# A change to a kernel

A Trainium2 kernel in raw Bass. Each change is traced through the code before it is run; then its result is given, and at the end why.

## The inputs

From the reference program:

~~~python
D_MODEL = 1024
BATCH = 1
SEQ = 256
DEPTH = 1
CONV_A_WIDTH = 512
CONV_A_K = 3
DN_HEADS = 8
DN_DK = 128
DN_DV = 128
DN_CONV_K = 5
CHUNK = 64
DN_QK = DN_HEADS * DN_DK
DN_VW = DN_HEADS * DN_DV
N_BRANCH = 2
D_FF = 2816
N_MOD = 9
EPS = 1e-6
SPLIT_SIZES = (
    CONV_A_WIDTH,
    CONV_A_WIDTH,
    CONV_A_WIDTH,
    2 * DN_QK + DN_VW,
    DN_VW,
    4 * DN_HEADS,
    N_BRANCH * D_MODEL,
)
IN_COLS = sum(SPLIT_SIZES)
SPLIT_OFFSETS = tuple(int(v) for v in np.cumsum(SPLIT_SIZES)[:-1])
DEPTH_2 = 2
N_MIXERS = 2
N_ATTN_LAYERS = (DEPTH_2 + 1) // 2
N_MLSTM_LAYERS = DEPTH_2 // 2
DA_HEADS = 8
DA_HEAD_DIM = 64
DA_V_DIM = 2 * DA_HEAD_DIM
DA_PROJ = 3 * DA_HEADS * 2 * DA_HEAD_DIM
Q_BLOCK = 128
REL_BUCKETS = 32
REL_MAX_DIST = 128
ML_HEADS = 4
ML_V_DIM = D_MODEL // ML_HEADS
ML_QK_DIM = ML_V_DIM // 2
ML_CHUNK = 64
CONV_WIDTH = 4
ML_QK_WIDTH = 2 * ML_HEADS * ML_QK_DIM
ML_V_WIDTH = ML_HEADS * ML_V_DIM
D_FF_2 = 4 * D_MODEL
_drawn_inputs = setup_inputs
def setup_inputs(seed=0):
    out = dict(first_inputs(seed))
    for name, value in second_inputs(seed + 1).items():
        if name != "x":
            out[name + "_2"] = value
    return out
def setup_inputs(seed=0):
    import zlib
    import numpy as np
    out = dict(_drawn_inputs(seed))
    spreads = {}
    factors = {'norm_ffn1': 4.169,
     'dn_norm': 8.0,
     'norm_ffn2': 7.014,
     'attn_lambda_q1_2': 8.0,
     'mlstm_norm_2': 2.844,
     'mlstm_b_i_2': 64.0,
     'mlstm_conv_b_2': 33.446,
     'mlstm_head_norm_2': 3.848}
    for name, (base, spread) in spreads.items():
        noise = np.random.default_rng([zlib.crc32(name.encode()), seed]).standard_normal(out[name].shape)
        drawn = base * np.exp(spread * noise) if base else spread * noise
        out[name] = __import__('jax').numpy.asarray(drawn.astype(out[name].dtype))
    for name, factor in factors.items():
        out[name] = (out[name] * factor).astype(out[name].dtype)
    return out
~~~

## The kernel

This version passes the check below. Parts that the changes do not touch are left out, as marked.

~~~python
from contextlib import ExitStack
import concourse.bass as bass
import numpy as np
from concourse import mybir
F32 = mybir.dt.float32
F32R = mybir.dt.float32r
ALU = mybir.AluOpType
ACT = mybir.ActivationFunctionType
AX = mybir.AxisListType
P = 128
S = 256
D = 1024
KD = D // P
FF = 2816
KF = FF // P
NMOD = 9
# ... lines 17 to 19 left out
CH = 64
# ... lines 21 to 33 left out
B_ADA, CONV_A = 128, 200
# ... lines 35 to 37 left out
def constants():
    r = np.arange(P)
    half, loc = r // CH, r % CH
# ... lines 41 to 46 left out
    i = np.arange(CH)
    def compact(m):
        return np.stack([m[t, half[t] * CH + i] for t in range(P)])
    parts = {
        "ident": np.eye(P), "ones": np.ones((P, P)), "m01": m01, "m23": m23, "block": same,
# ... lines 52 to 78 left out
    after = np.where(k[None, :] >= q[:, None], 0.0, NEG)
# ... lines 80 to 91 left out
    def link(self, instruction):
        instruction.then_inc(self.sem, 1)
        self.n += 1
        self.engine.wait_ge(self.sem, self.n)
# ... lines 96 to 101 left out
class Plan:
# ... lines 103 to 132 left out
    def ada(self, p, late=True, halves=(0, 1)):
# ... lines 134 to 138 left out
        if p not in BY_VECTOR:
            self.group("ada", p)
    def bank(self, *key):
        return self.sums[key]
# ... lines 143 to 229 left out
BY_VECTOR = (4, 5, 6, 7, 8, 17)
# ... lines 231 to 259 left out
def build(nc, A, out):
# ... lines 261 to 269 left out
    with ctx:
# ... lines 271 to 288 left out
        prm = sm("prm", [P, 3 * P])
        modc = sm("modc", [P, NMOD * KD])
# ... lines 291 to 309 left out
        def cs(name):
            a, n = C_at[name]
            return cst[:, a:a + n]
# ... lines 313 to 332 left out
        decb = at("decb", [P, 4, HG, CH], F32, dl + 8 * KB)
        dec = at("dec", [P, 4, HG, CH], F32, dl + 12 * KB)
        st = at("st", [P, 2, HG, P], F32, dl + 8 * KB)
        bmat = at("bmat", [P, 4, HG, CH], F32, dl + 16 * KB)
        tmpc = at("tmpc", [P, 4, HG, CH], F32, dl + 20 * KB)
        oacc = at("oacc", [P, 2, HG, P], F32, dl + 20 * KB)
        pcs = at("pcs", [P, 4, HG, CH], F32, dl + 24 * KB)
# ... lines 340 to 343 left out
        amat = at("amat", [P, 4, HG, CH], F32, dl + 28 * KB)
        osq = at("osq", [P, 2, HG, P], F32, dl + 28 * KB)
        tmat = at("tmat", [P, 4, HG, CH], F32, dl + 32 * KB)
# ... lines 347 to 350 left out
        attm = at("attm", [P, 4, HG, CH], F32, 88 * KB)
# ... lines 352 to 389 left out
        def row_at(p):
            return arow[4 if p == 13 else p % 2 + (2 if p in (14, 15) else 0)]
# ... lines 392 to 395 left out
        def bank(i):
            return ps[i][:, :]
# ... lines 398 to 405 left out
        bank_free = {b: s(f"bank_free{b}") for b in (0, 1, 5, 6, 10, 13)}
# ... lines 407 to 420 left out
        def chunk(ap, c):
            o = (0, 2, 3, 1)[c] * CH
            return ap[:, o:o + CH]
        PAIR = [0, 1, 1, 0]
        SIDES = (slice(0, CH), slice(CH, P))
# ... lines 426 to 453 left out
        def mod_at(i):
            return modc[:, i * KD:(i + 1) * KD]
        def gain_at(name):
# ... lines 457 to 459 left out
            return prm[:, o:o + KD]
# ... lines 461 to 465 left out
        def _(sp):
            def load(i):
                kind, n = plan.loads[i]
                r = i % SLOTS
                if i >= SLOTS:
                    before, m = plan.loads[i - SLOTS]
                    if before == "ada":
                        p, a = divmod(m, 2)
                        if p in BY_VECTOR:
                            sp.wait_ge(s("row_sums"), 2 * BY_VECTOR.index(p) + a + 1)
# ... lines 476 to 498 left out
                    sp.dma_start(cst[:, 512:], A["consts"][:, 512:]).then_inc(s("consts_rest"), 16)
                if i == 16:
                    wba_in = A["w_in"][0].rearrange("(k p) n -> p k n", p=P)[:, :, 5632:5664]
                    sp.dma_start(wba, wba_in).then_inc(s("wba_in"), 16)
                if 17 <= i < 21:
                    j, n = i - 17, ("a_log_fwd", "a_log_bwd", "dt_bias_fwd", "dt_bias_bwd")[i - 17]
                    sp.dma_start(abc[:, j, :], A[n].broadcast_to([P, HD])).then_inc(s("abc_in"), 16)
                if 21 <= i < 25:
                    j, n = i - 21, ("q1", "q2", "k1", "k2")[i - 21]
                    sp.dma_start(lamv[:, j, :], A[f"attn_lambda_{n}_2"].broadcast_to([P, 64])).then_inc(s("small_in"), 16)
                if 25 <= i < 27:
                    sp.dma_start(bif[:, i - 25:i - 24], A[("mlstm_b_i_2", "mlstm_b_f_2")[i - 25]].rearrange("a h -> h a"))\
                        .then_inc(s("small_in"), 16)
                if i == 27:
                    sp.dma_start(wg2, A["mlstm_w_in_2"][0].rearrange("(k p) n -> p k n", p=P)[:, :, 3072:3080])\
                        .then_inc(s("small_in"), 16)
                if i == cst2_after:
                    sp.dma_start(cst2, A["consts2"][:, 384:]).then_inc(s("consts2_in"), 16)
            for t in range(2):
                sp.wait_ge(s(f"y_ready{t}"), 2)
                cols = slice(t * 512, t * 512 + 512)
                sp.dma_start(out[0].rearrange("(t p) d -> p t d", p=P)[:, :, cols], y_tm[:, :, cols])\
                    .then_inc(s(f"stored{t}"), 16)
            for t in range(2):
                sp.wait_ge(s(f"stored{t}"), 16)
        @block.gpsimd
        def _(pool):
            pool.memset(cpad, 0.0).then_inc(s("cpad_zero"), 1)
            for n in range(LAST + 1):
                for h in ((0, 1) if by_pool(n) else (1,)):
                    src, k = raw_half(n, h)
                    half = (2 * n + h) % HALVES
                    pool.wait_ge(hi_ready, 2 * n + h + 1)
                    for kt in range(k):
                        pool.tensor_tensor(w_lo[half][:, kt, :], src[:, kt, :], w_hi[half][:, kt, :].bitcast(F32),
                                           ALU.subtract).then_inc(low_ready(n, h)[0], 1)
        @block.tensor
        def _(pe):
            def open_bank(*key):
                b, before = plan.bank(*key)
                if before:
                    pe.wait_ge(bank_free[b], before)
                for other, n in plan.shared.get(key, ()):
                    pe.wait_ge(bank_free[other], n)
                return b
            def ada_sums(p, halves=(0, 1)):
                b = open_bank("ada", p) if 0 in halves else plan.bank("ada", p)[0]
                for a in halves:
                    r = arrived(pe, ("ada", 2 * p + a))
                    for k in range(4):
                        mm = pe.matmul(bank(b)[32 * k:32 * k + 32, :], cpad[:, 4 * a + k, :], raw4[r][:, k, :],
                                       start=(a == 0), stop=(a == 1), skip_group_check=True)
                    mm.then_inc(s("ada_sums"), 1)
            def mod_sums(p):
                if p in BY_VECTOR:
                    pe.wait_ge(s("row_sums"), 2 * BY_VECTOR.index(p) + 2)
                else:
                    b, before = plan.bank("ada", p)
# ... lines 557 to 564 stand in the diff
                i = (2 * n + h) % HALVES
                sem, count = low_ready(n, h)
                ks = range(0, 4) if wide else kparts(nk)[h]
                if h == 0:
                    pe.wait_ge(sem, count)
                by_tile = ready and ready[2] == 1
                for m, kt in [(m, kt) for kt in ks for m in range(2)] if by_tile else [(m, kt) for m in range(2) for kt in ks]:
                    if m == 0 and h:
                        pe.wait_ge(sem, count - (ks.stop - 1 - kt))
                    if m == 0 and ready and kt % ready[2] == 0:
                        pe.wait_ge(ready[0], ready[1] + (k0 + kt) // ready[2] + 1)
                    x, y = (w[i][:, kt - ks.start, m * P:(m + 1) * P] for w in (w_hi, w_lo))
                    z = hl(k0 + kt)
                    if b >= 10:
                        o = bank(b - 10 + m)
                        pe.matmul(two(b - 10 + m), x, z, start=(first and kt == ks.start), stop=False,
                                  skip_group_check=True)
                        mm = pe.matmul(o[:, 0:S], y, z[:, 0, :], start=False, stop=(last and kt == ks.stop - 1),
                                       skip_group_check=True)
                        continue
                    for q, (a, c) in enumerate(((x, 0), (x, 1), (y, 0))):
                        mm = pe.matmul(bank(b)[:, m * S:(m + 1) * S], a, z[c] if type(z) is tuple else z[:, c, :],
                                       start=(first and m == 0 and kt == ks.start and q == 0),
                                       stop=(last and kt == ks.stop - 1 and q == 2), skip_group_check=True)
                mm.then_inc(halves_done, 1)
            U, MIDS = (lambda k: u_hl[:, k]), (lambda k: mid_hl[:, :, k])
            MH = lambda k: (m_hl[0][:, k, :], m_hl[1][:, k, :])
            def slab(key, group, hl, q=0, nq=1, ready=None):
                n = plan.slab[key]
                b = open_bank(*group) if q == 0 else plan.bank(*group)[0]
                half(n, 0, b, hl, q == 0, False, ready)
                half(n, 1, b, hl, False, q == nq - 1, ready)
            def u_ready(norm):
                return s("u_ready"), 8 * SPLIT.index(norm), 1
            def warm(n):
                for _ in range(n):
                    pe.matmul(bank(7), cs("ident"), cst[:, 0:512], start=True, stop=True, skip_group_check=True)
            def squares(norm, tiles=(0, 1, 6, 7)):
                v = NORMS.index(norm)
                if 0 in tiles:
                    pe.wait_ge(s("sum_ready"), v + 1)
                for k in (0, 1) if norm in LATE[:-1] else tiles:
                    if k == 6:
                        pe.wait_ge(s("sq_ready"), 4 * v + 4)
                    last = k == (1 if norm in LATE[:-1] else 7)
                    if norm == "final2":
                        for t in range(2):
                            mm = pe.matmul(bank(2)[:, t:t + 1], uf[:, k, t * P:(t + 1) * P], cs("ones")[:, 0:1],
                                           start=(k == 0 and t == 0), stop=last, skip_group_check=True)
                        continue
                    mm = pe.matmul(bank(2)[:, 0:S], cs("ones"), uf[:, k, :], start=(k == 0), stop=last,
                                   skip_group_check=True)
                    if norm == "attn":
                        mm = pe.matmul(bank(2)[:, S:2 * S], cs("ones"), sq2[0][:, k, :], start=False, stop=last,
                                       skip_group_check=True)
                if 6 in tiles:
                    mm.then_inc(s("ss_ready"), 1)
# ... lines 622 to 654 left out
            def turned_out(c):
                pe.wait_ge(s("hg_ready"), c + 1)
                for k in (2 * c, 2 * c + 1):
                    for t in range(2):
                        mm = pe.transpose(bank(3 + 2 * (k // 4) + t)[:, (k % 4) * P:(k % 4 + 1) * P],
                                          hg[:, k, t * P:(t + 1) * P], cs("ident"))
# ... lines 661 to 673 left out
            for k in range(KD):
                for t in range(2):
                    mm = pe.transpose(bank(3 + k // 2)[:, (k % 2) * S + t * P:(k % 2) * S + (t + 1) * P],
                                      x_tm[:, t, k * P:(k + 1) * P], cs("ident"))
# ... lines 678 to 682 left out
            for j, rows in enumerate((ROWS1, ROWS2, ROWS3)):
                mm = pe.transpose(bank(7)[:, j * P:j * P + rows], prow[0:rows, j, :], cs("ident")[0:rows, 0:rows])
# ... lines 685 to 714 left out
            def mixer():
# ... lines 716 to 727 left out
                for b, key in ((5, ("ada", 13)), (6, ("mod", 13))):
                    pe.wait_ge(bank_free[b], plan.bank(*key)[1] + 1)
# ... lines 730 to 739 left out
            def gates():
                pe.wait_ge(s("wba_in"), 16)
                pe.wait_ge(s("uf_full"), 1)
                for p in range(2):
                    for side, rows in enumerate(SIDES):
                        c = 3 - p if side else p
                        for kt in range(KD):
                            mm = pe.matmul(bank(3)[rows, 32 * p:32 * p + 32], uf[:, kt, c * CH:(c + 1) * CH],
                                           wba[:, kt, :], start=(kt == 0), stop=(kt == KD - 1))
                mm.then_inc(s("ba_ps"), 1)
            def gate_sums():
                pe.wait_ge(s("g_ready"), 1)
                pe.matmul(bank(4)[:, 0:16], cs("m01"), tk(TGN)[:, 0:16], start=True, stop=True)
                pe.matmul(bank(4)[:, 16:32], cs("m23"), tk(TGN)[:, 16:32], start=True, stop=True)
                for c, m in enumerate(("block", "lowones", "highones")):
                    mm = pe.matmul(bank(4)[:, 32 + 32 * c:64 + 32 * c], cs(m), tk(TGN), start=True, stop=True)
                mm.then_inc(s("g_ps"), 1)
            def spread(hh):
                pe.wait_ge(s("g_dp"), hh + 1)
                for j in range(2):
                    mm = pe.matmul(bank(2 + j), cs("block"), dec[:, 2 * j:2 * j + 2].rearrange("q n h c -> q (n h c)"),
                                   start=True, stop=True)
                mm.then_inc(s("g_pd"), 1)
            def delta(hh, fill):
                H = [hh * HG + h for h in range(HG)]
                idn = cs("ident")
                if hh:
                    follow.next("d_dp")
                pe.wait_ge(s("silu_done"), 4 + 6 * hh)
                for p in range(2):
                    for h in range(HG):
                        for side in range(2):
                            c = 3 - p if side else p
                            kc = chunk(qkv[:, HD + H[h], :], c)
                            o = (p * HG + h) * CH
                            pe.matmul(bank(6)[SIDES[side], o:o + CH], kc, kc, start=True, stop=True)
                            mm = pe.matmul(bank(7)[SIDES[side], o:o + CH], kc, chunk(qkv[:, H[h], :], c),
                                           start=True, stop=True)
                mm.then_inc(s("d_pd"), 1)
                def turned(b, base):
                    for p in range(2):
                        for h in range(HG):
                            mm = pe.transpose(bank(b + p)[:, h * P:(h + 1) * P], pslice(qkv[:, base + H[h], :], p), idn)
                        mm.then_inc(s("d_pa"), 1)
                turned(4, HD)
                fill("a1")
                follow.next("d_ap")
                pe.wait_ge(s("g_da"), hh + 1)
                for p in range(2):
                    for h in range(HG):
                        o = 8 + p * HG + h
                        mm = pe.matmul(bank(2)[:, o:o + 1], pslice(sqq[:, h, :], p), cs("ones")[:, 0:1],
                                       start=True, stop=True)
                mm.then_inc(s("d_pa"), 1)
                fill("a1b")
                fill("a2")
                def over(rows, n):
                    return rows if n < 2 else SIDES[1 - SIDES.index(rows)]
                def pieces(b, left, right, into, out_of):
                    for q in range(2):
                        for h in range(HG):
                            for rows in SIDES:
                                for j in range(2):
# ... lines 803 to 814 stand in the diff
                pieces(4, pcs, unit, stay, stay)
                fill("a5")
                follow.next("d_ap")
                pe.wait_ge(s("silu_done"), 6 + 6 * hh)
                turned(2, 2 * HD)
                follow.next("d_dp")
                for j in range(2):
                    follow.next("d_ap")
                for level in range(5):
                    if level:
                        for j in range(2):
                            follow.next("d_dp")
                    pieces(4, bmat, unit, over, stay)
                    if not level:
                        follow.next("d_dp")
                    pieces(6, amat, lambda rows, n, h: bmat[rows, n, h, :], over, stay)
                    fill(f"p{level}")
                    for j in range(2):
                        follow.next("d_ap")
                        follow.next("d_dp")
                    pieces(2, tmat, lambda rows, n, h: pcs[rows, n, h, :], stay, over)
                    fill(f"l{level}")
                for j in range(2):
                    follow.next("d_dp")
                for n in range(4):
                    p = PAIR[n]
                    fill(f"s{n}a")
                    if n:
                        for b, base in ((2, HD), (3, 0)):
                            follow.next("d_dp")
                            for h in range(HG):
                                for d in range(2):
                                    side = side_of(n, d)
                                    c = 3 - p if side else p
                                    mm = pe.matmul(bank(b)[SIDES[side], h * P:(h + 1) * P],
                                                   chunk(qkv[:, base + H[h], :], c), st[:, d, h, :],
                                                   start=True, stop=True)
                            mm.then_inc(s("d_pd" if b == 2 else "d_pa"), 1)
                    fill(f"s{n}b")
                    follow.next("d_dp")
                    for h in range(HG):
                        for rows in SIDES:
                            mm = pe.matmul(bank(4)[rows, h * P:(h + 1) * P], bmat[rows, n, h, :], rr[rows, h, :],
                                           start=True, stop=True)
                    mm.then_inc(s("d_pd"), 1)
                    fill(f"s{n}c")
                    follow.next("d_dp")
                    if n < 3:
                        for h in range(HG):
                            for d in range(2):
                                rows = SIDES[side_of(n, d)]
                                mm = pe.matmul(bank(6 + d)[:, h * P:(h + 1) * P], ktm[rows, p, h, :], vns[rows, h, :],
                                               start=True, stop=True)
                        mm.then_inc(s("d_pd"), 1)
                    follow.next("d_ap")
                    for h in range(HG):
                        for rows in SIDES:
# ... lines 872 to 883 left out
            def attention():
                def evicted(j):
                    b, before = plan.bank("aqkv", j)
                    pe.wait_ge(bank_free[b], before + 1)
# ... lines 888 to 897 left out
                def values(g):
# ... lines 899 to 901 left out
                    for t in range(2):
                        for i in range(2):
                            mm = pe.transpose(bank(4)[:, (2 * t + i) * P:(2 * t + i + 1) * P],
                                              qa[:, 16 + 2 * g + i, t * P:(t + 1) * P], cs("ident"))
                    mm.then_inc(s("a_vT"), 1)
                def turned(h):
# ... lines 908 to 910 left out
                    for j, o in enumerate((256, 0, 128)):
                        mm = pe.transpose(bank(6)[:, j * P:(j + 1) * P], aa[h % 2][:, o:o + P], cs("ident"))
# ... lines 913 to 927 left out
                def out_turned(part):
                    pe.wait_ge(s("a_on"), part + 1)
                    for h in range(4):
                        for t in range(2):
                            mm = pe.transpose(bank(OUT_BANKS[part][h // 2])[:, (h % 2) * S + t * P:(h % 2) * S + (t + 1) * P],
                                              otm[:, t, 4 * part + h, :], cs("ident"))
# ... lines 934 to 998 left out
            def mlstm():
# ... lines 1000 to 1006 left out
                def values(h):
                    b, before = plan.bank("mvo", h)
                    pe.wait_ge(bank_free[b], before + 1)
                    if h:
                        pe.wait_ge(s("m_v"), h)
                    for t in range(2):
                        for i in range(2):
                            mm = pe.transpose(bank(7)[:, (2 * t + i) * P:(2 * t + i + 1) * P],
                                              vo[:, 2 * h + i, t * P:(t + 1) * P], cs("ident"))
                    mm.then_inc(s("m_vT"), 1)
                def cols():
                    pe.wait_ge(s("m_m"), 1)
                    for t in range(2):
                        for i, r in enumerate((4, 7)):
                            o = 384 + 8 * t + 4 * i
                            mm = pe.transpose(bank(3)[:, o:o + 4], rows2[0:4, r, t * P:(t + 1) * P], cs("ident")[0:4, 0:4])
# ... lines 1023 to 1040 left out
                def product(h):
# ... lines 1042 to 1048 left out
                    for out_c, v_c in ((lambda t: num[:, t * S:(t + 1) * S], v),
                                       (lambda t: den[:, 400 + t:401 + t], [cs("ones")[:, 0:1]] * 2)):
# ... lines 1051 to 1054 left out
                def turned(h):
# ... lines 1056 to 1062 left out
                    for m in range(2):
                        for t in range(2):
                            mm = pe.transpose(bank(MT[h])[:, m * S + t * P:m * S + (t + 1) * P],
                                              ytm[h % 2][:, t, m * P:(m + 1) * P], cs("ident"))
# ... lines 1067 to 1125 left out
        def _(act):
# ... lines 1127 to 1149 left out
            def row_out(p):
# ... lines 1151 to 1154 left out
                act.copy(row_at(p), bank(b)).then_inc(bank_free[b], 1)
# ... lines 1156 to 1168 left out
            def shifted(name):
                first = 8 * SPLIT.index(name)
                shift = {"ffn1": 0, "mix": 3, "ffn2": 6}[name]
                for k in range(KD):
                    if name == "ffn1" and k % 4 == 0:
                        b, before = plan.bank("mod", k // 4)
                        act.wait_ge(bank_free[b], before + 1)
# ... lines 1176 to 1178 left out
            def fresh(name, key, c):
                b, before = plan.bank(*key)
                act.wait_ge(bank_free[b], before + 1)
# ... lines 1182 to 1189 left out
                if name == "attn":
                    for k in (2 * c, 2 * c + 1):
                        op = act.activation(sq2[c][:, k % 2, :], hT[:, k, :], ACT.Square,
                                            scale=prm[:, NRM["final"] + k:NRM["final"] + k + 1])
                op.then_inc(s("sq_ready"), 1)
            def ffn(name, norm_name, then):
# ... lines 1196 to 1204 left out
                for i in range(11):
# ... lines 1206 to 1213 left out
                    act.wait_ge(bank_free[ba], before_a + 1)
# ... lines 1215 to 1232 left out
            def evict(key, dst, f=None):
                b, _ = plan.bank(*key)
                filled(key)
                op = act.copy(dst, two(b)) if f is None else act.activation(dst, two(b), f)
                op.then_inc(bank_free[b], 1)
# ... lines 1238 to 1284 left out
            def take(kind, key, after):
                if kind == "qkv":
# ... lines 1287 to 1295 left out
                    for m in range(2):
                        op = act.activation(cacc[n % 2][:, m, :], two(b)[:, m, :], ACT.Copy, scale=prm[:, k + m:k + m + 1])
                    op.then_inc(bank_free[b], 1)
                elif kind == "c":
                    evict((kind, key), yaf[:, 2 * key:2 * key + 2, :])
                elif kind == "b":
                    b, before = plan.bank(kind, key)
                    act.wait_ge(bank_free[b], before + 1)
# ... lines 1304 to 1572 left out
            def mlstm():
                def silu2(e):
                    m = MSILU[e]
                    act.wait_ge(s("m_conv"), e + 1)
                    for k in range(2):
                        t = 2 * m + k
                        op = act.activation(qk2[:, t, :], cac2[e % 2][:, k, :], ACT.Silu,
                                            bias=prm[:, CONV2_B + t:CONV2_B + t + 1])
# ... lines 1581 to 1603 left out
                def gate(h):
                    b, before = plan.bank("mvo", 4 + h)
                    act.wait_ge(bank_free[b], before + 1)
# ... lines 1607 to 1634 left out
                sums(0)
                silu2(3)
                sums(1)
                ahead(first + 7)
                roots(0)
                values(2)
                ahead(first + 8)
                exps(2)
                exps(3)
                values(3)
                ahead(first + 9)
                sums(2)
                ahead(first + 10)
                sums(3)
                roots(1)
                gate(0)
                gate(1)
                ahead(first + 11)
                gate(2)
                high(0)
                high(1)
                gate(3)
                high(2)
                high(3)
                table(ACT.Sqrt)
                columns("mo", 4, "mlp1")
            ffn("f1", "ffn1", "mix")
            mixer()
            ffn("f2", "ffn2", "attn")
            attention()
            mlp("m0", "mlp0", "mlstm")
            mlstm()
            mlp("m1", "mlp1", "final2")
            act.wait_ge(s("ss_ready"), len(NORMS))
            act.activation(rms[:, 0:2], bank(2)[:, 0:2], ACT.Sqrt, scale=1.0 / D, bias=cc[:, 0:1]).then_inc(s("rms_ready"), 1)
            act.wait_ge(s("r_ready"), 1)
            for t in range(2):
                act.wait_ge(s("y_T"), t + 1)
                act.activation(y_tm[:, 1, 512 * t:512 * t + 512], bank(4 + 2 * t), ACT.Copy, scale=rstd[:, 1:2])\
                    .then_inc(s(f"y_ready{t}"), 1)
        @block.vector
        def _(dve):
            chain = Chain(dve, s("dve_order"))
            link = chain.link
            mul, add, sub = ALU.mult, ALU.add, ALU.subtract
            dve.memset(cc[:, 0:1], EPS)
            dve.memset(cc[:, 1:2], 0.0)
            dve.memset(cc[:, 2:3], 1.0).then_inc(s("cc_set"), 1)
            def ahead(n):
                if n >= LAST or by_pool(n + 1):
                    return
                src, k = raw_half(n + 1, 0)
                half = (2 * n + 2) % HALVES
                dve.wait_ge(hi_ready, 2 * n + 3)
                dve.tensor_tensor(w_lo[half][:, 0:k, :], src, w_hi[half][:, 0:k, :].bitcast(F32), sub)\
                    .then_inc(low_ready(n + 1, 0)[0], 1)
            def filled(key):
                dve.wait_ge(halves_done, 2 * plan.slab[key] + 2)
# ... lines 1693 to 1700 stand in the diff
                r = arrived(dve, ("ada", 2 * p + a))
                if a == 0:
                    dve.wait_ge(s("mod_sums"), turn(p) - 1)
                else:
                    dve.wait_ge(s("row_sums"), done)
                row = row_at(p)
                for k in range(4):
                    x, c = raw4[r][:, k, :], cpad[:, 4 * a + k, 0:1]
                    op = (dve.scalar_tensor_tensor(row, x, c, row, mul, add) if a or k else
                          dve.tensor_scalar(row, x, c, None, mul))
                    if k < 3:
                        link(op)
                        yield
                op.then_inc(s("row_sums"), 1)
                yield
            def square(c):
                sl = slice(2 * c, 2 * c + 2)
                dve.tensor_tensor(uf[:, sl, :], hT[:, sl, :], hT[:, sl, :], mul).then_inc(s("sq_ready"), 1)
            def summed(name, c):
                if c == 0 or c == 3 and name not in LATE[:-1]:
                    return
                dve.wait_ge(s("sq_ready"), 4 * NORMS.index(name) + c + 1)
                op = dve.tensor_tensor(uf[:, 0:2, :], uf[:, 0:2, :], uf[:, 2 * c:2 * c + 2, :], add)
                if name == "attn":
                    op = dve.tensor_tensor(sq2[0], sq2[0], sq2[c], add)
                if c == (3 if name in LATE[:-1] else 2):
                    op.then_inc(s("sum_ready"), 1)
                else:
                    link(op)
            MODS = {"ffn1": 0, "mix": 3, "ffn2": 6}
            def gains(name):
                g = prm[:, NRM[name]:NRM[name] + KD]
                if name in MODS:
                    link(dve.scalar_tensor_tensor(gcol[:, 0:KD], mod_at(MODS[name] + 1), 1.0, g, add, mul))
                    return gcol[:, 0:KD]
                return g
            def root(name):
                dve.wait_ge(s("rms_ready"), [n for n in NORMS if not n.startswith("mlp")].index(name) + 1)
                link(dve.reciprocal(rstd, rms))
            def low(name, c):
                dve.wait_ge(s("u_hi_ready"), 8 * SPLIT.index(name) + 2 * c + 2)
                g = gain_at(name)
                for k in (2 * c, 2 * c + 1):
                    op = dve.scalar_tensor_tensor(u_lo[:, k, :], hT[:, k, :], g[:, k:k + 1], u_hi[:, k, :].bitcast(F32), mul, sub)
                op.then_inc(s("u_ready"), 2)
            def scaled(g, k):
                dve.scalar_tensor_tensor(uf[:, k, :], hT[:, k, :], g[:, k:k + 1], rstd, mul, mul).then_inc(s("uf_ready"), 1)
            def shifted_low(name, k):
                dve.wait_ge(s("u_hi_ready"), 8 * SPLIT.index(name) + k + 1)
                dve.scalar_tensor_tensor(u_lo[:, k, :], uf[:, k, :], mod_at(MODS[name])[:, k:k + 1],
                                         u_hi[:, k, :].bitcast(F32), add, sub).then_inc(s("u_ready"), 1)
            def norm(name):
                g = gains(name)
                ahead(plan.slab[FIRST[0] if name == "mix" else ("f2", 0, 0)])
                root(name)
                for k in range(KD):
                    scaled(g, k)
                    if k:
                        shifted_low(name, k - 1)
# ... lines 1760 to 1763 left out
            def total(key, dst):
                b, before = plan.bank(*key)
                dve.wait_ge(s(f"low_out{b}"), before_ups(key) + 1)
                for m in range(2):
                    op = dve.tensor_tensor(dst[:, m, :], two(b - 10 + m)[:, 0, :], lowp[b != 10][:, m, :], add)
                op.then_inc(bank_free[b], 1)
                dve.wait_ge(bank_free[b], before + 1)
            def residual(key, c, then, gate=None, factor=None):
                b, before = plan.bank(*key)
                sl = slice(2 * c, 2 * c + 2)
                if b < 10 and factor is not None:
                    link(dve.tensor_tensor(sil, two(b), factor[:, None, :].broadcast_to([P, 2, S]), mul))
                    op = dve.tensor_tensor(hT[:, sl, :], hT[:, sl, :], sil, add)
                elif b < 10 and gate is None:
                    op = dve.tensor_tensor(hT[:, sl, :], hT[:, sl, :], two(b), add)
                elif b < 10:
                    for m in range(2):
                        k = 2 * c + m
                        op = dve.scalar_tensor_tensor(hT[:, k, :], two(b)[:, m, :], gate[:, k:k + 1], hT[:, k, :], mul, add)
                else:
                    for part in range(2):
                        for m in range(2):
                            k = 2 * c + m
                            x = two(b - 10 + m)[:, part, :]
                            op = dve.scalar_tensor_tensor(hT[:, k, :], x, gate[:, k:k + 1], hT[:, k, :], mul, add)
                        if part == 0:
                            link(op)
                op.then_inc(bank_free[b], 1)
                dve.wait_ge(bank_free[b], before + 1)
# ... lines 1793 to 1852 left out
            dve.tensor_copy(prm[:, 0:ROWS1], bank(7)[:, 0:ROWS1])
            dve.tensor_copy(prm[:, P:P + ROWS2], bank(7)[:, P:P + ROWS2])
            link(dve.tensor_copy(prm[:, 2 * P:2 * P + ROWS3], bank(7)[:, 2 * P:2 * P + ROWS3]))
            dve.tensor_tensor(gain_at("attn"), prm[:, NRM["final"]:NRM["final"] + KD], prm[:, NRM["attn"]:NRM["attn"] + KD], mul)
# ... lines 1857 to 1866 left out
            def take(kind, key, low):
                if low is not None:
# ... lines 1869 to 1873 left out
                if kind == "qkv":
                    hh, j = key
                    n = 6 * hh + j
                    dve.wait_ge(bank_free[b], before + 1)
# ... lines 1878 to 1880 left out
                elif kind == "v":
                    bc, before_c = plan.bank("c", key)
                    dve.wait_ge(bank_free[bc], before_c + 1)
                    filled((kind, key))
                    sl = slice(2 * key, 2 * key + 2)
                    dve.tensor_tensor(cv[:, sl, 1:1 + S], yaf[:, sl, :], two(b), mul).then_inc(bank_free[b], 1)
                    dve.wait_ge(bank_free[b], before + 1)
                elif kind == "b":
                    filled((kind, key))
                    y = yaf[:, 2 * key:2 * key + 2, :]
                    dve.tensor_tensor(y, y, two(b), mul).then_inc(bank_free[b], 1)
                    return key
                return None
            def ya_out(j, h):
                b, before = plan.bank("ga", 2 * j + h)
                dve.wait_ge(bank_free[b], before + 1)
# ... lines 1897 to 1899 left out
                dve.tensor_tensor(y, y, two(b), mul).then_inc(bank_free[b], 1)
            def conv(n, m):
                k = 8 * (n % 6 // 2) + HG * (n // 6) + 2 * (n % 2) + m
                y = cacc[n % 2][:, m, :]
                for t in (0, 1, 3, 4):
                    w = prm[:, CONV_DN + 24 * t + k:CONV_DN + 24 * t + k + 1]
                    x = pad[n % 2][:, m, t:t + S]
                    op = dve.scalar_tensor_tensor(y, x, w, y, mul, add)
# ... lines 1908 to 1911 left out
            def conv_a(t):
                for m in range(4):
                    w = prm[:, CONV_A + 4 * t + m:CONV_A + 4 * t + m + 1]
                    x = cv[:, m, t:t + S]
                    op = (dve.tensor_scalar(yaf[:, m, :], x, w, None, mul) if t == 0 else
                          dve.scalar_tensor_tensor(yaf[:, m, :], x, w, yaf[:, m, :], mul, add))
# ... lines 1918 to 1923 left out
            def fill_pieces(items):
                before, low, due, rest = None, None, None, None
                for kind, key in items:
# ... lines 1927 to 1936 left out
                    elif low is not None:
# ... lines 1938 to 1945 left out
                    if rest is not None:
                        conv(rest, 1)
                        rest = None
                    if due is not None:
# ... lines 1950 to 1960 left out
            def mixer():
# ... lines 1962 to 1993 left out
                for j in range(4):
# ... lines 1995 to 1998 left out
                    dve.tensor_tensor(mt, gb[j // 2][:, sl, :], two(b), mul).then_inc(bank_free[b], 1)
                    dve.wait_ge(bank_free[b], before + 1)
                    x = yao[j // 2][:, sl, :]
                    dve.tensor_tensor(x, x, mt, add).then_inc(s("mg_f"), 1)
# ... lines 2003 to 2011 left out
            def gates():
# ... lines 2013 to 2015 left out
                link(dve.tensor_tensor(v2(TX), bank(3)[:, 0:64].rearrange("p (a b) -> p a b", a=2)[:, :, 16:32],
                                       abc[:, None, 2:4, :].rearrange("p o a b -> p o (a b)").broadcast_to([P, 2, 16]), add))
                dve.scalar_tensor_tensor(tk(TAB), tk(TX), -1.0, tk(TX), mul, ALU.max).then_inc(s("sp_abs"), 1)
                dve.wait_ge(s("sp_ln"), 1)
                link(dve.scalar_tensor_tensor(tk(TX), tk(TX), 0.0, tk(TAB), ALU.max, add))
# ... lines 2021 to 2034 left out
            def over(x, m):
                return x[:, None, :].broadcast_to([P, m, CH])
            def decay_rows(hh):
                dve.wait_ge(s("g_ready"), 1)
                for n in range(4):
                    op = dve.tensor_tensor(dec[:, n], wide(of(TGN, hh)[:, n], CH), over(cs("c01" if n < 2 else "c23"), HG), mul)
                op.then_inc(s("g_dp"), 1)
            def decay_logits(hh):
                dve.wait_ge(s("g_pd"), hh + 1)
                for n in range(4):
                    src = bank(2 + n // 2)[:, (n % 2) * S:(n % 2 + 1) * S].rearrange("q (h c) -> q h c", h=HG)
                    op = dve.tensor_tensor(dec[:, n], src, wide(of(TGS, hh)[:, n], CH), sub)
                link(op)
                for n in range(4):
                    op = dve.tensor_tensor(dec[:, n], dec[:, n], over(cs("neg01" if n < 2 else "neg23"), HG), add)
# ... lines 2050 to 2055 left out
            def delta(hh, fill):
# ... lines 2057 to 2062 left out
                link(dve.tensor_tensor(own, bank(6).rearrange("q (m c) -> q m c", c=CH), over(cs("identc"), 2 * HG), mul))
                link(dve.tensor_reduce(ssk, own, AX.X, add))
                dve.tensor_scalar(ssk, ssk, EPS, None, add).then_inc(s("ssk_ready"), 1)
# ... lines 2066 to 2072 left out
                for n in range(4):
                    op = dve.tensor_tensor(decb[:, n], dec[:, n], wide(t4(TRK)[:, n], CH), mul)
# ... lines 2075 to 2081 left out
                lv = cs("levels").rearrange("q (l c) -> q l c", l=6)
                link(dve.tensor_tensor(flat(tmpc), flat(pcs), over(lv[:, 0], 4 * HG), mul))
                dve.tensor_tensor(flat(bmat), over(cs("identc"), 4 * HG), flat(tmpc), sub).then_inc(s("d_dp"), 1)
# ... lines 2085 to 2099 left out
                for level in range(5):
                    mask = lv[:, level + 1:level + 2, :].broadcast_to([P, 2 * HG, CH])
                    for j in range(2):
                        follow.next("d_pd")
                        dve.tensor_tensor(flat(pcs[:, 2 * j:2 * j + 2]), bank(6 + j).rearrange("q (m c) -> q m c", c=CH),
                                          mask, mul).then_inc(s("d_dp"), 1)
                    fill(f"p{level}")
                    for j in range(2):
                        follow.next("d_pd")
                        x = flat(bmat[:, 2 * j:2 * j + 2])
                        dve.tensor_tensor(x, x, bank(2 + j).rearrange("q (m c) -> q m c", c=CH), sub)\
# ... lines 2111 to 2115 left out
                def squared(p):
                    link(dve.tensor_tensor(osq[:, p], oacc[:, p], oacc[:, p], mul))
                    link(dve.tensor_reduce(tk(TX, 8)[:, HG * p:HG * p + HG], osq[:, p], AX.X, add))
                for n in range(4):
                    p = PAIR[n]
                    fill(f"s{n}a")
                    if n:
                        link(dve.tensor_tensor(t1, vtm[:, p], wide(nk[:, p], P), mul))
                        follow.next("d_pd")
                        for h in range(HG):
                            op = dve.scalar_tensor_tensor(rr[:, h, :], bank(2)[:, h * P:(h + 1) * P],
                                                          t4(TAB)[:, n, h:h + 1], t1[:, h, :], mul, add)
# ... lines 2128 to 2135 left out
                    if n < 3:
# ... lines 2137 to 2142 left out
                        for d in range(2):
                            bd = bank(6 + d).rearrange("q (h c) -> q h c", h=HG)
                            op = (dve.tensor_tensor(st[:, d], st[:, d], bd, add) if n else dve.tensor_copy(st[:, d], bd))
                        op.then_inc(s("d_dp"), 1)
                    if n:
                        follow.next("d_ad")
                        if n >= 2:
                            link(dve.tensor_tensor(t3, t3, oacc[:, p], add))
                    follow.next("d_pd")
                    b5 = bank(5).rearrange("q (h c) -> q h c", h=HG)
                    op = dve.tensor_tensor(oacc[:, p], t3, b5, add) if n else dve.tensor_copy(oacc[:, p], b5)
# ... lines 2154 to 2173 left out
                for j in (2 * hh, 2 * hh + 1):
                    b, before = plan.bank("z", j)
                    dve.wait_ge(bank_free[b], before + 1)
                for p in range(2):
                    follow.next("d_pd")
                    for h in range(HG):
                        t = hh * HG + h
                        op = dve.scalar_tensor_tensor(pair(qkv[:, t, :], p),
                                                      bank(2 + p)[:, h * P:(h + 1) * P].rearrange("q (c t) -> q c t", c=2),
                                                      prm[:, DN_NORM:DN_NORM + 1], pair(zs[hh][:, h, :], p), mul, mul)
# ... lines 2184 to 2186 left out
            def mlp(name, norm_name, then):
# ... lines 2188 to 2192 left out
                for j in range(16):
# ... lines 2194 to 2201 left out
                    if j == 1:
                        dve.wait_ge(s("ss_ready"), NORMS.index(norm_name) + 1)
                        link(dve.tensor_scalar(rms, bank(2)[:, 0:S], 1.0 / D, EPS, mul, add))
# ... lines 2205 to 2226 left out
            def evict(key, dst, r):
                b, _ = plan.bank(*key)
                filled(key)
                return dve.tensor_tensor(dst, two(b), r[:, None, :].broadcast_to([P, 2, S]), mul).then_inc(bank_free[b], 1)
            def attention():
                dve.wait_ge(s("small_in"), 16 * 7)
                link(dve.tensor_tensor(lamv[:, 0:2, :], lamv[:, 0:2, :], lamv[:, 2:4, :], mul))
                dve.tensor_reduce(lam[:, 0:2], lamv[:, 0:2, :], AX.X, add).then_inc(s("a_lam"), 1)
# ... lines 2235 to 2245 left out
                def first_norm(c):
                    for k in (2 * c, 2 * c + 1):
                        op = dve.scalar_tensor_tensor(hT[:, k, :], hT[:, k, :], prm[:, NRM["final"] + k:NRM["final"] + k + 1],
                                                      rstd, mul, mul)
                    link(op)
                def scores(h):
# ... lines 2252 to 2255 left out
                    for m in range(2):
                        op = dve.scalar_tensor_tensor(x[:, m, :], bank(2 + m)[:, 0:384], 64 ** -0.5, tz[:, h, :], mul, add)
# ... lines 2258 to 2260 left out
                    dve.tensor_reduce(c[:, :, 0:1], x[:, :, 256:384], AX.X, ALU.max, negate=True)
                    dve.tensor_reduce(c[:, :, 1:2], x[:, :, 0:256], AX.X, ALU.max, negate=True).then_inc(s("a_max"), 1)
                def combine(h):
# ... lines 2264 to 2273 left out
                    for blk, (o, n) in enumerate(((256, 128), (0, 256))):
                        op = dve.scalar_tensor_tensor(a[:, o:o + n], x[:, 0, o:o + n], r[:, blk:blk + 1], a1t[:, o:o + n], mul, add)
# ... lines 2276 to 2290 left out
                def biases():
                    dve.wait_ge(s("tz_in"), 16)
                    dve.wait_ge(s("consts2_in"), 16)
                    link(dve.tensor_tensor(tz[:, :, 0:S], tz[:, :, 0:S],
                                           cs2("causal")[:, None, :].broadcast_to([P, 8, S]), add))
# ... lines 2296 to 2300 left out
                link(dve.tensor_scalar(lam[:, 4:5], lam[:, 4:5], -LAMBDA_INIT, None, add))
                link(dve.tensor_scalar(lam[:, 6:7], prm[:, SUBLN:SUBLN + 1], 1.0 - LAMBDA_INIT, None, mul))
# ... lines 2303 to 2336 left out
                g2 = prm[:, NRM["mlstm"]:NRM["mlstm"] + KD]
# ... lines 2338 to 2360 left out
            def mlstm():
                IG, X, T, LF, AR, CM, NCM, EM, ONE = range(9)
# ... lines 2363 to 2369 left out
                def conv2(e):
                    b, before = plan.bank("mqk", MSILU[e])
                    dve.wait_ge(bank_free[b], before + 1)
                    if e >= 2:
                        dve.wait_ge(s("m_qk"), e - 1)
                    for t in range(4):
                        for m in range(2):
                            c = CONV2 + 8 * t + 2 * MSILU[e] + m
                            w, x, y = prm[:, c:c + 1], pad2[e % 2][:, m, t:t + S], cac2[e % 2][:, m, :]
                            op = (dve.tensor_scalar(y, x, w, None, mul) if t == 0 else
                                  dve.scalar_tensor_tensor(y, x, w, y, mul, add))
# ... lines 2381 to 2383 left out
                def logits():
                    dve.wait_ge(s("m_gates"), 1)
                    dve.tensor_tensor(row(IG), bank(3)[0:4, 0:S], rstd[0:4, :], mul)
                    link(dve.tensor_tensor(row(X), bank(3)[32:36, 0:S], rstd[32:36, :], mul))
                    dve.tensor_scalar(row(IG), row(IG), bif[:, 0:1], None, add)
                    link(dve.tensor_scalar(row(X), row(X), bif[:, 1:2], None, add))
                    dve.memset(row(ONE), 1.0)
                    dve.scalar_tensor_tensor(row(T), row(X), -1.0, row(X), mul, ALU.max).then_inc(s("m_x"), 1)
                def scans():
                    dve.wait_ge(s("m_ln"), 1)
                    link(dve.scalar_tensor_tensor(row(LF), row(X), 0.0, row(T), ALU.min, sub))
                    link(dve.tensor_tensor_scan(row(X), row(ONE), row(LF), 0.0, mul, add))
                    link(dve.tensor_tensor(row(AR), row(IG), row(X), sub))
                    link(dve.tensor_tensor_scan(row(CM), row(ONE), row(AR), 0.0, mul, ALU.max))
                    dve.tensor_scalar(row(NCM), row(CM), -1.0, None, mul)
                    dve.tensor_tensor(row(EM), row(X), row(CM), add).then_inc(s("m_m"), 1)
                def spread(h):
                    rowp, x = bank(2)[:, (h % 2) * S:(h % 2 + 1) * S], ex2[h % 2]
                    dve.wait_ge(s("m_row"), h // 2 + 1)
                    dve.tensor_tensor(x[:, 0:S], rowp, cs2("after"), add)
                    dve.tensor_tensor(x[:, S:S + P], rowp[:, P:S], cs2("after")[:, 0:P], add).then_inc(s("m_d"), 1)
# ... lines 2405 to 2411 left out
                def squared(g):
# ... lines 2413 to 2424 left out
                    dve.scalar_tensor_tensor(root2[:, sl], ss2[:, sl], 1.0 / 256, dsq2[:, sl], mul, add).then_inc(s("m_r2"), 1)
# ... lines 2426 to 2434 left out
                def gated(h):
                    dve.wait_ge(s("m_T"), h + 1)
                    dve.wait_ge(s("m_o"), h + 1)
                    for m in range(2):
                        k = 2 * h + m
                        op = dve.scalar_tensor_tensor(uf[:, k, :], two(MT[h])[:, m, :], prm[:, HEAD_NORM + k:HEAD_NORM + k + 1],
# ... lines 2441 to 2537 left out
~~~

## The check

Each version is built for the chip and then run in the instruction-level simulator with its race detector on. The run must end, and the outputs must be finite and agree with the reference within bounds. A version can fail by a data race, a semaphore race, a deadlock, NaN or inf, wrong values, a read of memory that it has not written, or a refusal by the build. The simulator fills memory that was never written with NaN and refuses most reads of bytes that still belong to an earlier tile. The race detector takes semaphore waits and drains, with what follows from them, as order. Queue order serves between TensorE's matmuls and transposes, except in the row-tile case below; on another engine it does not order a compute instruction's write after an earlier compute instruction's read, whatever the distance. It also counts as data races, when nothing orders them, two engines on one PSUM bank and 32-partition quadrant, reads included; two matmuls from different row tiles of one tiling mode into one bank and quadrant; and two Pool instructions in which different Q7 cores both read or both write the same 16 partitions, the cores being counted from each operand's start partition. A wait on an engine's compute instruction covers its earlier compute instructions. Most reads of SBUF or PSUM bytes last written under another tensor's name are refused, padding included.

## Change 1, to the kernel above

~~~diff
--- before.py
+++ after.py
@@ -557,8 +557,7 @@
                     pe.wait_ge(bank_free[b], before + 1)
                 b = open_bank("mod", p)
                 for q in range(4):
-                    mm = pe.matmul(bank(b)[:, q:q + 1], row_at(p)[:, q * P:(q + 1) * P], cs("ones")[:, 0:1],
-                                   start=True, stop=True, skip_group_check=True)
+                    mm = pe.transpose(bank(b)[:, q * P:(q + 1) * P], row_at(p)[:, q * P:(q + 1) * P], cs("ident"))
                 mm.then_inc(s("mod_sums"), 1)
             def half(n, h, b, hl, first, last, ready=None):
                 w, k0, nk, col, wide = plan.slabs[n]
@@ -803,12 +802,15 @@
                                     n = 2 * j + q
                                     o = (q * HG + h) * CH
                                     x = out_of(rows, n)
-                                    mm = pe.matmul(bank(b + j)[into(rows, n), o:o + CH], left[x, n, h, :],
-                                                   right(x, n, h), start=True, stop=True)
+                                    y = bank(b + j)[into(rows, n), o:o + CH]
+                                    if right is unit:
+                                        mm = pe.matmul(y, left[x, n, h, :], cs("ident")[x, x], start=True, stop=True)
+                                    else:
+                                        mm = pe.matmul(y, left[x, n, h, :], right(x, n, h), start=True, stop=True)
                                     if q == 1 and h == HG - 1 and rows == SIDES[1]:
                                         mm.then_inc(s("d_pa" if b == 4 else "d_pd"), 1)
                 stay = lambda rows, n: rows
-                unit = lambda rows, n, h: cs("ident")[rows, rows]
+                unit = None
                 follow.next("d_dp")
                 for _ in range(2):
                     follow.next("d_ap")
@@ -1693,8 +1695,11 @@
             def mod_out(p):
                 b, before = plan.bank("mod", p)
                 dve.wait_ge(s("mod_sums"), turn(p) + 1)
-                dve.tensor_tensor(modc[:, 4 * p:4 * p + 4], bank(b)[:, 0:4], prm[:, B_ADA + 4 * p:B_ADA + 4 * p + 4], add)\
-                    .then_inc(bank_free[b], 1)
+                x = bank(b).rearrange("q (c r e) -> q c r e", c=4, r=4)
+                x = bank(b).rearrange("q (c t) -> q c t", c=4) if p in BY_VECTOR else x[:, :, :, 0]
+                m = modc[:, 4 * p:4 * p + 4]
+                link(dve.tensor_reduce(m, x, AX.X, add))
+                dve.tensor_tensor(m, m, prm[:, B_ADA + 4 * p:B_ADA + 4 * p + 4], add).then_inc(bank_free[b], 1)
                 dve.wait_ge(bank_free[b], before + 1)
             def rows(p, a):
                 done = 2 * BY_VECTOR.index(p) + a
~~~

### Trace

1. The diff, hunk by hunk.
 - `mod_sums`: four `[P,1]` matmuls against `ones` become four `pe.transpose` calls, which write all 512 fp32 columns of the mod bank. `mod_sums` is still incremented once.
 - `pieces`: the output is named `y`, and a branch on `right is unit` uses `cs("ident")[x, x]` directly. Banks 2 to 7, `d_pa` and `d_pd` stay.
 - `unit` goes from a lambda to `None`.
 - `mod_out`: a PSUM reduce into `modc`, a `link`, then an in-place add of `prm`. It touches `dve_order` and `bank_free[b]`.

2. What should each mod column be? The old matmul gave out[m,q] = the sum over k of row[k, q*128+m], k = 0..127. The new transpose gives out[m, q*128+k] = row[k, q*128+m]. For q=0 it writes columns 0..127, for q=1 128..255, for q=3 384..511. All 128 partitions are written each time. A bank holds 512 fp32, so q=3 ends exactly at the bank's end. What remains is the sum over k, now on the Vector engine.

3. Does the reduce cover the right k for p in `BY_VECTOR`? `rows` does `dve.tensor_scalar(row, x, c, None, mul)` and then accumulates with `c = cpad[:, 4 * a + k, 0:1]`. Each of 128 partitions holds its own partial product. The view `"q (c t) -> q c t", c=4` is [128,4,128], and `AX.X` sums t = 0..127 into [128,4]. That is the old sum in another order, in fp32.

4. And for the others, such as p=0? `ada_sums` writes `bank(b)[32 * k:32 * k + 32, :]` for k=0..3 with `cpad[:, 4 * a + k, :]` as the stationary operand. The row copied by `act.copy(row_at(p), bank(b))` therefore has column j of cpad at partition 32k+j. The new view `(c r e)` with c=4, r=4 gives e=32, and `[:, :, :, 0]` keeps k = 0, 32, 64, 96. Do partitions 32k+1..31 carry anything the old sum included? `pool.memset(cpad, 0.0)` zeroes cpad. The writer of its condition column is in left-out lines, but the vector path takes column 0 alone as the whole condition, while the old ones-matmul summed all 32 columns. Both paths gave right results, so the other columns add nothing. Four terms suffice: at a=0 the bank is overwritten and at a=1 it accumulates, so partition 32k holds both halves. The values agree.

5. Are the transpose's operands legal? The stationary data are `row_at(p)[:, q*P:(q+1)*P]`, [128,128] in SBUF, which already stood as a matmul operand beside fp32 `ones`. The output is 128 partitions by 128 fp32 in one bank. The same form runs for `x_tm` with `cs("ident")`. `parts` puts `ident` first and `ones` next, so both lie in columns 0..255 of `cst`, below the 512 where the later `consts_rest` load begins. No new constant load is needed.

6. Who else may hold columns 4..511 of the mod bank? Formerly only columns 0:4 were written, so a tenant elsewhere could now be overwritten. Where `before` is not 0, `open_bank("mod", p)` waits `pe.wait_ge(bank_free[b], before)`, and it walks `plan.shared`, so the previous tenant in the plan is released as a whole bank. The race rule is also per bank and quadrant, not per column. Later tenants need the increment, which sits on the final add. In the mixer, for instance, `plan.bank(*key)[1] + 1` is awaited for bank 6 with ("mod", 13). The wider write stays inside the ownership span.

7. Do accumulation bits left by the transposes hurt a later group? They set bits on more columns than the old matmul did. A later `half` in a single bank starts with `first and m == 0` (with `b >= 10` each `m` starts its own bank), and `start` clears the whole bank × quadrants. The Trainium skill's PSUM page states this zero region is the full 2 KiB bank over the written quadrants. The second half `m == 1` then overwrites on clear bits. `ada_sums` starts each 32-partition quadrant itself. `skip_group_check` is dropped for the new calls, but transposes without it already enter banks 4 to 7, after skipped-check work such as `warm` in bank 7.

8. Does the Vector engine read before the transposes end? `dve.wait_ge(s("mod_sums"), turn(p) + 1)` remains, and the increment sits on the q=3 transpose. A wait on it covers q=0..2, as PE matmuls complete in program order. For turn 0 the wait value is 1, met after the first mod. The next is 2, so counts are unchanged.

9. Is the in-place add ordered after the reduce? `link(dve.tensor_reduce(m, x, AX.X, add))` increments `dve_order`, raises n and waits for it. The add reads m after that. The Vector page warns that a same-engine read after write needs a semaphore; the link is one. Could the chain count drift when `rows` yields between links? Each link waits before it returns, so an interleaved `mod_out` sees a settled counter. The closing `bank_free[b]` increment comes after the reduce has finished its PSUM read, and the add writes the final `modc`. In `ffn1`, `shifted` waits `before + 1` on it, and later readers wait for later Vector work, so none can take the partial sum.

10. Are the reduce shapes legal? There is one PSUM input, of [128,4,128] or a strided [128,4,4], and an fp32 SBUF output [128,4] at `modc[:, 4p:4p+4]`. For p=17 that is 68..71, inside 72 columns. `tensor_reduce` already maps a 3-D input to 2-D for `ssk`. The stride of 32 fp32 costs only speed. Every element read was written.

11. Does the row buffer get reused too early? For a==0, `rows` waits `mod_sums` at `turn(p) - 1`. The increment still follows all four reads of the row, since the transposes are its only readers on PE. Nothing moved here.

12. `pieces` with the sentinel: for `pieces(4, pcs, unit, stay, stay)`, x is rows, and the right operand is ident[0:64,0:64] or [64:128,64:128], as the lambda gave. For `pieces(4, bmat, unit, over, stay)` at n=0 y is on the same side, and at n=3 on the other side; x stays rows. The lambda received x too, so the operand is identical. The two other calls, with `amat` and `tmat`, pass lambdas, which are not None. `unit` is bound before the first call, and the closure finds it. `start`, `stop` and the increments are unchanged. Uses in lines 872 to 883 are not printed; the printed calls all go through `pieces`.

13. The forecast weighs the wide transpose write over the mod bank as the riskiest access. `open_bank("mod", p)` closes it against the bank's planned tenants before the write, and the final `bank_free[b]` increment after it. The in-place add is closed by `link`, and the `[:, :, :, 0]` selection by cpad's single live column. No fault remains, so the version should pass.

Verdict before the run: it passes the check (chance of passing: 91 in 100).

### Result

The version passed the check. It also gave the right result on a Trainium2 chip.

## Why change 1 passed

A near version failed with a data race:

~~~text
RaceCondition: Single-core race (core 0)
READ(modc_67) without proper synchronization with prior op WRITE(modc_67) which is DVE instruction #33, but this READ is only synchronized with DVE instructions through #32.
Prior Instruction I-15932 : DVE TensorTensor wait:S[bank_free1]>=3 out=[dt.float32@modc_67_set:[[72, 128], [1, 4]]] in=[dt.float32@modc_67_set:[[72, 128], [1, 4]], dt.float32@prm_66_set+128:[[384, 128], [1, 4]]] op=AluOpType.add  update:S[dve_order]++1
[cut]
~~~

From that version to this one:

~~~diff
--- before.py
+++ after.py
@@ -1699,7 +1699,7 @@
                 x = bank(b).rearrange("q (c t) -> q c t", c=4) if p in BY_VECTOR else x[:, :, :, 0]
                 m = modc[:, 4 * p:4 * p + 4]
-                dve.tensor_reduce(m, x, AX.X, add).then_inc(bank_free[b], 1)
+                link(dve.tensor_reduce(m, x, AX.X, add))
+                dve.tensor_tensor(m, m, prm[:, B_ADA + 4 * p:B_ADA + 4 * p + 4], add).then_inc(bank_free[b], 1)
                 dve.wait_ge(bank_free[b], before + 1)
-                link(dve.tensor_tensor(m, m, prm[:, B_ADA + 4 * p:B_ADA + 4 * p + 4], add))
             def rows(p, a):
                 done = 2 * BY_VECTOR.index(p) + a
~~~

The fragile place is `mod_out`, where one Vector instruction became two and the second rewrites `modc` in place. In `ffn1` the Scalar engine learns that a `modc` slice is ready through `bank_free[b]`: `shifted` has `act.wait_ge(bank_free[b], before + 1)`. In the passing version `link(dve.tensor_reduce(m, x, AX.X, add))` finishes the sum first. The add with `prm` then carries `.then_inc(bank_free[b], 1)`, so that increment announces the final value and also comes after the reduce's PSUM read.

The near version put the `bank_free[b]` increment on the reduce and linked the add after the wait. Its message shows this: the prior instruction is the add on `modc_67`, with `wait:S[bank_free1]>=3` and `update:S[dve_order]++1`. A read of `modc_67` is synchronized with DVE only through #32, while the add is #33. The reader is cut from the message; it is likely one on another engine that waited on `bank_free`, since the link already makes the Vector queue wait. The rule comes from the message and the check: a semaphore wait on an engine's compute instruction covers that instruction and the engine's earlier compute instructions, not a later write.

The wider PSUM write is held against the bank's planned tenants by `open_bank("mod", p)`, and the reduce is held until the transposes end by `dve.wait_ge(s("mod_sums"), turn(p) + 1)`.

The trace in hindsight. The forecast was right. Step 9 decided it: the closing increment follows the final write, "so none can take the partial sum", which is the fault the near version's run shows. Step 4 holds in "the old ones-matmul summed all 32 columns": `cs("ones")[:, 0:1]` summed all 128 row partitions, that is the 32 columns of cpad for each of four k. Steps 4 and 13 rested on cpad's unprinted writer, inferred from the agreement of the two paths; the pass settles that the `[:, :, :, 0]` selection gives right values. Steps 6 and 12 leaned on unprinted plan counts and on the unprinted lines after `pieces`; the pass leaves no fault there. Step 7's doubt over dropping `skip_group_check` is also settled.

To carry over. To carry over, when one instruction that both writes a result and signals it is split in two, check that the semaphore other engines wait on is raised by the last write of the result, by a later compute instruction of its engine, or behind a wait or an explicit drain that covers that write, and that a wait or an explicit drain orders the in-place second step after the first.
